# A change to a kernel

A Trainium2 kernel in raw Bass. Each change is traced through the code before it is run; then its result is given, and at the end why.

## The inputs

From the reference program:

~~~python
D_MODEL = 1024
BATCH = 1
SEQ = 256
DEPTH = 1
HEAD_DIM = 64
NSA_HEADS = 8
NSA_KV_GROUPS = 2
NSA_HPG = NSA_HEADS // NSA_KV_GROUPS
NSA_WIDTH = NSA_HEADS * HEAD_DIM
NSA_KV_COLS = NSA_KV_GROUPS * HEAD_DIM
FOX_HEADS = 8
FOX_WIDTH = FOX_HEADS * HEAD_DIM
CMP_BLOCK = 32
CMP_STRIDE = 16
CMP_HIDDEN = 256
SEL_BLOCK = 64
SEL_TOPN = 16
SEL_Q_BLOCK = 32
WINDOW = 512
Q_BLOCK = 128
N_EXPERTS = 32
TOP_K = 4
D_FF = D_MODEL
SWIGLU_LIMIT = 7.0
SWIGLU_ALPHA = 1.702
RMS_EPS = 1e-6
NEG_INF = -1e30
FORCED_SCORE = 1e9
S1 = NSA_WIDTH
S2 = S1 + 6 * NSA_KV_COLS
S3 = S2 + 3 * NSA_HEADS
S4 = S3 + 3 * FOX_WIDTH
S5 = S4 + FOX_HEADS
D_IN = S5 + 2 * D_MODEL
kernel_name = 'hybrid_nsa_fox_moe_block'
~~~

The reference program's inputs, by name, type and shape:

~~~text
x: float32 [1, 256, 1024]
g_attn: float32 [1, 1024]
w_in: float32 [1, 1024, 4896]
qn_nsa: float32 [1, 64]
kn_cmp: float32 [1, 64]
kn_sel: float32 [1, 64]
kn_win: float32 [1, 64]
pos_cmp_k: float32 [1, 32, 64]
w_ck1: float32 [1, 2048, 256]
b_ck1: float32 [1, 256]
w_ck2: float32 [1, 256, 64]
b_ck2: float32 [1, 64]
pos_cmp_v: float32 [1, 32, 64]
w_cv1: float32 [1, 2048, 256]
b_cv1: float32 [1, 256]
w_cv2: float32 [1, 256, 64]
b_cv2: float32 [1, 64]
b_nsa_gate: float32 [1, 24]
qn_fox: float32 [1, 64]
kn_fox: float32 [1, 64]
b_forget: float32 [1, 8]
w_up_nsa: float32 [1, 512, 1024]
w_up_fox: float32 [1, 512, 1024]
b_merge: float32 [1, 2048]
w_out: float32 [1, 1024, 1024]
g_mlp: float32 [1, 1024]
w_router: float32 [1, 1024, 32]
b_router: float32 [1, 32]
w_e_gate: float32 [1, 32, 1024, 1024]
b_e_gate: float32 [1, 32, 1024]
w_e_up: float32 [1, 32, 1024, 1024]
b_e_up: float32 [1, 32, 1024]
w_e_down: float32 [1, 32, 1024, 1024]
b_e_down: float32 [1, 32, 1024]
~~~

## The kernel

This version passes the check below. Parts that the changes do not touch are left out, as marked.

~~~python
from contextlib import ExitStack
import concourse.bass as bass
from concourse import mybir
ALU = mybir.AluOpType
ACT = mybir.ActivationFunctionType
F32 = mybir.dt.float32
I32 = mybir.dt.int32
AX = mybir.AxisListType
P = 128
T = 256
NT = T // P
D = 1024
KD = D // P
DH = 64
DE = DH + 1
HN = 8
G = 2
HF = 8
NC = 16
CMP_BLOCK, CMP_STRIDE = 32, 16
E = 32
C = 64
ROUNDS = T // C
TOPK = 4
# ... lines 25 to 33 left out
R_GA, R_GM, R_PK, R_PV, R_BK1, R_BV1, R_BM = 0, 8, 16, 32, 48, 50, 52
R_QN, R_KC, R_KS, R_KW, R_QF, R_KF, R_ALL = 68, 69, 70, 71, 72, 73, 74
B_GATE, B_CK2, B_CV2, B_ROUTER, B_ALL = 0, 32, 96, 160, 192
def build(nc, a, out):
    with ExitStack() as ctx:
        def sb(name, shape, dt=F32):
            return ctx.enter_context(nc.sbuf_tensor(name, shape, dt))
        def sem(name):
            return ctx.enter_context(nc.semaphore(name))
        banks = [ctx.enter_context(nc.psum_tensor(f"bank{i}", [P, 512], F32)) for i in range(4)]
        bank45 = ctx.enter_context(nc.psum_tensor("bank45", [P, 2, 512], F32))
        bank67 = ctx.enter_context(nc.psum_tensor("bank67", [P, 2, 512], F32))
        PJ = [banks[0], banks[1]]
        S = [banks[2], banks[3]]
        TB = [bank45[:, 0, :], bank45[:, 1, :]]
        OB = [bank67[:, 0, :], bank67[:, 1, :]]
        ring = sb("ring", [P, SLOTS, 4096])
        x = sb("x", [P, NT, D])
        xn = sb("xn", [P, NT, D])
        hT = sb("hT", [P, KD, T])
        rows = sb("rows", [P, 4096])
        heads = sb("heads", [P, 7168])
        late = sb("late", [P, 4096])
        work = sb("work", [P, 2304])
        vrow = sb("vrow", [R_ALL, P])
        vcol = sb("vcol", [P, R_ALL])
        scaled = sb("scaled", [P, 18])
        brow = sb("brow", [1, B_ALL])
        w_c2 = sb("w_c2", [P, 2, 2, DH])
        w_r = sb("w_r", [P, KD, E])
        ident = sb("ident", [P, P])
        causal = sb("causal", [P, T])
        before = sb("before", [P, P])
        upto = sb("upto", [P, P])
        ones = sb("ones", [P, P])
# ... lines 69 to 71 left out
        cneg = sb("cneg", [P, NT, NC])
        slot_no = sb("slot_no", [P, C])
# ... lines 74 to 79 stand in the diff
        o = 0
        q_tok = tok(o, HN); o += NT * HN * DE
# ... lines 82 to 89 left out
        vs = xflat[:, 0:256].rearrange("p (t g d) -> p t g d", t=NT, g=G)
        vw = xflat[:, 256:512].rearrange("p (t g d) -> p t g d", t=NT, g=G)
        fv = xflat[:, 512:1536].rearrange("p (t h d) -> p t h d", t=NT, h=HF)
        kc_dup = xflat[:, 1536:2048].rearrange("p (t g u d) -> p t g u d", t=NT, g=G, u=2)
        vc_dup = late[:, 2048:2560].rearrange("p (t g u d) -> p t g u d", t=NT, g=G, u=2)
        e_rows = late[0:E, 0:2048].rearrange("p (m n) -> p m n", m=2)
        v_block = late[:, 2560:3072].rearrange("p (h d) -> p h d", h=HN)
        mergeT = late[:, :].rearrange("p (c t) -> p c t", t=T)
        def feat(off, n):
            return heads[0:DE, off:off + n * T].rearrange("p (h t) -> p h t", t=T)
        qT, ksT, kwT = feat(0, HN), feat(2048, G), feat(2560, G)
# ... lines 101 to 107 left out
        b_down = heads[0:E, 6144:7168]
# ... lines 109 to 119 left out
        ss = sm_(2); rr = sm_(2); minus_half = sm_(8)
# ... lines 121 to 128 left out
        lg = sm_(64, "p (t e) -> p t e", t=NT); top8 = sm_(16, "p (t e) -> p t e", t=NT)
        above = sm_(64, "p (t e) -> p t e", t=NT)
        tot = sm_(8)
# ... lines 132 to 143 left out
        equal = work[:, 256:320].rearrange("p (t e) -> p t e", t=NT)
        count = work[:, 320:384].rearrange("p (t e) -> p t e", t=NT)
        chosen = work[:, 384:448].rearrange("p (t e) -> p t e", t=NT)
        comb = work[:, 448:512].rearrange("p (t e) -> p t e", t=NT)
        hot = work[:, 512:640].rearrange("p (t s) -> p t s", t=NT)
        hotw = work[:, 640:896].rearrange("p (t u s) -> p t u s", t=NT, u=2)
        hotT = work[:, 896:1152].rearrange("p (t q) -> p t q", t=NT)
        combT = work[0:E, 1152:1408].rearrange("p (t q) -> p t q", t=NT)
        e_sel = work[0:E, 1408:1472]
        rv0 = route[:, 0:4]
        x_in, vec_in, small_in, ebias_in, bdown_in, out_sent = map(sem, (
            "x_in", "vec_in", "small_in", "ebias_in", "bdown_in", "out_sent"))
        ring_in = [sem(f"ring_in{i}") for i in range(SLOTS)]
        vrow_set, pool_step, consts_made = map(sem, ("vrow_set", "pool_step", "consts_made"))
        mean_made, inv_made = sem("mean_made"), sem("inv_made")
        v_step, a_step, v_loop_step = sem("vector_step"), sem("scalar_step"), sem("vector_loop_step")
        vec_turned, vec_kept = sem("vec_turned"), sem("vec_kept")
        xn_made, xn_turned, hT_made = sem("xn_made"), sem("xn_turned"), sem("hT_made")
        proj_done, proj_read_a, proj_read_v = sem("proj_done"), sem("proj_read_a"), sem("proj_read_v")
        gates_kept, gates_tanh, f_abs, f_exp, f_ln, f_neg = map(sem, (
            "gates_kept", "gates_tanh", "f_abs", "f_exp", "f_ln", "f_neg"))
        f_summed, f_placed = sem("f_summed"), sem("f_placed")
        kv_turned, blk_made, hid_done, hid_in, hid_tanh, hid_made = map(sem, (
            "kv_turned", "blk_made", "hid_done", "hid_in", "hid_tanh", "hid_made"))
        ck_done, ck_kept, ck_turned, ck_ready = map(sem, ("ck_done", "ck_kept", "ck_turned", "ck_ready"))
        turned, kept_a, kept_v = sem("turned"), sem("kept_a"), sem("kept_v")
        cs_done, cs_max, cs_exp, cp_made, cp_turned, cpT_made, co_done, co_kept = map(sem, (
            "cs_done", "cs_max", "cs_exp", "cp_made", "cp_turned", "cpT_made", "co_done", "co_kept"))
        s_done, s_max, p_made, p_turned, pT_made, o_done, o_kept = map(sem, (
            "s_done", "s_max", "p_made", "p_turned", "pT_made", "o_done", "o_kept"))
# ... lines 174 to 179 stand in the diff
        hotw_made, hotw_turned, hotT_made = sem("hotw_made"), sem("hotw_turned"), sem("hotT_made")
        half_done = {m: sem(f"expert_{m}_half_done") for m in ("gate", "up", "down")}
        mat_done = {m: sem(f"expert_{m}_done") for m in ("gate", "up", "down")}
        g_made, sig_made, up_read, eh_made, eh_turned, ehT_made = map(sem, (
            "g_made", "sig_made", "up_read", "eh_made", "eh_turned", "ehT_made"))
        y_kept, spread_done, added, rows_added = map(sem, (
# ... lines 186 to 219 left out
            arrives[name] = (s, n_in[s])
        freed = {"kv": (proj_done, 2), "kw": (proj_done, 4), "q": (proj_done, 6), "ck1": (hid_done, 1),
# ... lines 222 to 228 stand in the diff
        ex_half = {"gate": (0, 1), "up": (2, 3), "down": (4, 5)}
        ex_src = {"gate": "w_e_gate", "up": "w_e_up", "down": "w_e_down"}
        def col(ap, n):
# ... lines 232 to 238 stand in the diff
                for src, c0, w in pieces:
                    sp.dma_start(view[name][:, :, c0:c0 + w], src).then_inc(ring_in[slot_of[name]], 16)
            def expert_loads(e, free):
                for m in ("gate", "up", "down"):
                    src = a[ex_src[m]][0, bass.ds(e, 1)] if not isinstance(e, int) else a[ex_src[m]][0, e:e + 1]
# ... lines 244 to 250 stand in the diff
            last = [b[0] for b in BLOCKS[-SLOTS:]]
            expert_loads(0, lambda m, h: freed[last[ex_half[m][h]]])
            with sp.Fori(1, E) as it:
                expert_loads(it, lambda m, h: ((half_done if h == 0 else mat_done)[m], it))
            sp.wait_ge(route_made, 1)
# ... lines 256 to 259 left out
            sp.wait_ge(rows_added, total)
            sp.dma_start(out[0].rearrange("(t p) n -> p t n", p=P), x[:, :, :]).then_inc(out_sent, 16)
            sp.wait_ge(out_sent, 16)
        @block.gpsimd
        def _(pool):
            n = [0]
            def step(ins):
                n[0] += 1
                ins.then_inc(pool_step, 1)
                pool.wait_ge(pool_step, n[0])
            nc.gpsimd.memset(vrow[:, :], 1.0).then_inc(vrow_set, 1)
            step(nc.gpsimd.memset(minus_half, -0.5))
            step(nc.gpsimd.memset(ident[:, :], 0.0))
            nc.gpsimd.affine_select(out=ident[:, :], in_=ident[:, :], compare_op=ALU.not_equal, fill=1.0,
                                    base=0, pattern=[[-1, P]], channel_multiplier=1).then_inc(consts_made, 1)
            step(nc.gpsimd.memset(ones[:, :], 1.0))
            nc.gpsimd.affine_select(out=upto[:, :], in_=ones[:, :], compare_op=ALU.is_ge, fill=0.0,
                                    base=0, pattern=[[1, P]], channel_multiplier=-1)
            nc.gpsimd.affine_select(out=before[:, :], in_=ones[:, :], compare_op=ALU.is_gt, fill=0.0,
                                    base=0, pattern=[[1, P]], channel_multiplier=-1)
            step(nc.gpsimd.memset(causal[:, :], 0.0))
            nc.gpsimd.affine_select(out=causal[:, :], in_=causal[:, :], compare_op=ALU.is_ge, fill=NEG,
                                    base=P, pattern=[[-1, T]], channel_multiplier=1)
            nc.gpsimd.iota(t_pos[:, :], pattern=[[P, NT]], base=0, channel_multiplier=1,
# ... lines 284 to 289 stand in the diff
            nc.gpsimd.tensor_scalar(cneg[:, :, :], cmask[:, :, :], -1.0, -NEG, ALU.add, ALU.mult)
            step(nc.gpsimd.memset(spread[:, :], 0.0))
            nc.gpsimd.affine_select(out=spread[:, :].rearrange("p (h c) -> p h c", h=HN),
                                    in_=spread[:, :].rearrange("p (h c) -> p h c", h=HN),
                                    compare_op=ALU.not_equal, fill=1.0, base=0,
                                    pattern=[[0, HN], [-1, NC]], channel_multiplier=1)
            step(nc.gpsimd.memset(own_head[:, :], 1.0))
            step(nc.gpsimd.affine_select(out=own_head[:, :], in_=own_head[:, :], compare_op=ALU.is_ge, fill=0.0,
                                         base=0, pattern=[[-NC, HN]], channel_multiplier=1))
            nc.gpsimd.affine_select(out=own_head[:, :], in_=own_head[:, :], compare_op=ALU.is_ge, fill=0.0,
                                    base=NC - 1, pattern=[[NC, HN]], channel_multiplier=-1)
# ... lines 301 to 305 left out
            for g in range(G):
                nc.gpsimd.iota(ck65[:, g, DH:DE], pattern=[[0, 1]], base=CMP_BLOCK - 1, channel_multiplier=CMP_STRIDE,
                               allow_small_or_imprecise_dtypes=True)
            for g in range(G):
                nc.gpsimd.iota(ks_tok[:, :, g, DH:DE], pattern=[[P, NT], [0, 1]], base=0, channel_multiplier=1,
                               allow_small_or_imprecise_dtypes=True)
# ... lines 312 to 318 stand in the diff
        def _(act):
            n = [0]
            def step(ins):
# ... lines 322 to 342 stand in the diff
                b, t, ps = i // 2, i % 2, PJ[i % 2]
                act.wait_ge(proj_done, i + 1)
                dve_before = i if i < 10 else 10
                if i >= 2 and b < 5:
# ... lines 347 to 353 stand in the diff
                    nc.scalar.activation(vs[:, t], kv[:, 3], ACT.Copy)
                    nc.scalar.activation(sq[i % 2][:, 0:P], ps[:, 256:384], ACT.Square).then_inc(proj_read_a, 1)
                elif b == 1:
                    nc.scalar.activation(vw[:, t], ps[:, 128:256].rearrange("p (g d) -> p g d", g=G), ACT.Copy)
                    nc.scalar.activation(gates[:, t], ps[:, 256:288], ACT.Copy).then_inc(gates_kept, 1)
                    nc.scalar.activation(sq[i % 2][:, 0:P], ps[:, 0:128], ACT.Square).then_inc(proj_read_a, 1)
                    if t == 1:
# ... lines 361 to 364 left out
                        nc.scalar.activation(fb[:, :, :], fa[:, :, :], ACT.Exp, scale=-1.0).then_inc(f_exp, 1)
# ... lines 366 to 369 left out
                else:
                    nc.scalar.activation(sq[i % 2], ps[:, :], ACT.Square).then_inc(proj_read_a, 1)
# ... lines 372 to 374 left out
            for u in range(0, len(UNITS), 2):
# ... lines 376 to 379 left out
                if u == 4:
                    act.wait_ge(cs_max, 1)
                    nc.scalar.activation(cp, cp, ACT.Exp).then_inc(cs_exp, 1)
            for m in range(24):
# ... lines 384 to 386 left out
                nc.scalar.activation(pr[m % 2][:, 0:P], sm[m % 2][:, 0:P], ACT.Exp, bias=nmx[:, m % 2, 0:1],
                                     accum_out=sums[:, m, 0:1])
                nc.scalar.activation(pr[m % 2][:, P:384], sm[m % 2][:, P:384], ACT.Exp, bias=nmx[:, m % 2, 1:2],
                                     accum_out=sums[:, m, 1:2]).then_inc(p_made, 1)
# ... lines 391 to 394 left out
            act.wait_ge(o_done, 3)
            act.dma_start(b_down, a["b_e_down"][0]).then_inc(bdown_in, 16)
# ... lines 397 to 404 stand in the diff
            def expert(it, first):
                if not first:
                    keep_y(it)
                act.wait_ge(g_made, it + 1)
# ... lines 409 to 417 stand in the diff
        @block.vector
        def _(dve):
            n = [0]
            def step(ins):
                n[0] += 1
                ins.then_inc(v_step, 1)
                dve.wait_ge(v_step, n[0])
            n_inv = [0]
            def inv_rms(dst, src, width):
# ... lines 427 to 452 stand in the diff
                step(nc.vector.tensor_reduce(ssq[:, 0:n_heads], sq[i % 2][:, 0:n_heads * DH].rearrange("p (h d) -> p h d", d=DH),
                                             AX.X, ALU.add))
                inv_rms(rrq[:, 0:n_heads], ssq[:, 0:n_heads], DH)
                nc.vector.tensor_tensor(dst, ps[:, c0:c0 + n_heads * DH].rearrange("p (h d) -> p h d", d=DH),
                                        col(rrq[:, 0:n_heads], DH), ALU.mult).then_inc(proj_read_v, 1)
# ... lines 458 to 467 left out
            nc.vector.tensor_tensor(fb[:, :, :], fa[:, :, :], gates[:, :, 24:32], ALU.subtract).then_inc(f_neg, 1)
# ... lines 469 to 500 left out
            nc.vector.scalar_tensor_tensor(out=hflat, in0=hid_b, scalar=1.0, in1=hid_a, op0=ALU.add, op1=ALU.mult).then_inc(hid_made, 1)
# ... lines 502 to 508 left out
            nc.vector.tensor_copy(vc16, S[1][0:NC, P:2 * P]).then_inc(ck_kept, 1)
# ... lines 510 to 551 left out
            nc.vector.tensor_copy(cpT, S[1][:, 0:T].rearrange("p (t q) -> p t q", t=NT)).then_inc(cpT_made, 1)
            dve.wait_ge(co_done, 1)
            nc.vector.tensor_copy(o_nsa[:, 0, :], OB[0])
            nc.vector.tensor_copy(o_nsa[:, 1, :], OB[1]).then_inc(co_kept, 1)
# ... lines 556 to 565 left out
            def keep_pT(m):
                dve.wait_ge(p_turned, m + 1)
                nc.vector.tensor_copy(prT[m % 2], TB[m % 2][:, 0:384]).then_inc(pT_made, 1)
# ... lines 569 to 592 left out
            for mix in range(2):
                for t2 in range(2):
                    dve.wait_ge(o_turned, 2 * mix + t2 + 1)
                    nc.vector.tensor_copy(oT[mix][:, 2 * t2:2 * t2 + 2, :],
                                          (S, TB)[mix][t2][:, :].rearrange("p (k t) -> p k t", k=2)).then_inc(oT_made, 1)
            dve.wait_ge(merge_made, 16)
            for c in range(KD):
                dve.wait_ge(up_done, c + 1)
                ps = PJ[c % 2]
                step(nc.vector.scalar_tensor_tensor(out=yT[:, c, :], in0=mergeT[:, c, :], scalar=1.0, in1=ps[:, 0:T],
                                                    op0=ALU.add, op1=ALU.mult))
                step(nc.vector.scalar_tensor_tensor(out=tmp_up, in0=mergeT[:, KD + c, :], scalar=1.0, in1=ps[:, T:2 * T],
# ... lines 605 to 639 stand in the diff
                                                      in1=chosen[:, t, :], op0=ALU.add, op1=ALU.mult)
# ... lines 641 to 652 stand in the diff
                step(nc.vector.scalar_tensor_tensor(out=tot[:, 1:2], in0=tot[:, 0:1], scalar=float(C * r), in1=tot[:, 1:2],
                                                    op0=ALU.is_gt, op1=ALU.add))
# ... lines 655 to 668 stand in the diff
                    k[0] += 1
                    ins.then_inc(v_loop_step, 1)
                    dve.wait_ge(v_loop_step, it * CHAIN + k[0])
                e = it if isinstance(it, int) else it & (E - 1)
                rv = route[:, :].rearrange("p (s j) -> p s j", j=4)
                rcols = rv[:, it:it + 2, :] if isinstance(it, int) else rv[:, bass.ds(it, 2), :]
                chain(nc.vector.tensor_copy(now.rearrange("p (s j) -> p s j", j=4), rcols))
                dve.wait_ge(gathered, it + 1)
                for t in range(NT):
                    last = nc.vector.tensor_scalar(hot[:, t, :], slot_no[:, :], now[:, 4 + t:5 + t], None, ALU.is_equal)
                last.then_inc(hot_made, 1)
                if not first:
                    dve.wait_ge(hotw_turned, it)
                for t in range(NT):
# ... lines 683 to 689 stand in the diff
                dve.wait_ge(mat_done["up"], it + 1)
                nc.vector.tensor_scalar(e_u, banks[2][:, :], LIMIT, -LIMIT, ALU.min, ALU.max).then_inc(up_read, 1)
                dve.wait_ge(up_read, it + 1)
                dve.wait_ge(g_made, it + 1)
                chain(nc.vector.scalar_tensor_tensor(out=e_u, in0=e_u, scalar=1.0, in1=e_g, op0=ALU.add, op1=ALU.mult))
                dve.wait_ge(sig_made, it + 1)
                nc.vector.tensor_tensor(e_h, e_u, e_sig, ALU.mult).then_inc(eh_made, 1)
                next_sel(it, chain)
                dve.wait_ge(eh_turned, it + 1)
                nc.vector.tensor_copy(e_hT, bank45[:, 0, :].rearrange("p (k h s) -> p k h s", h=2, s=C)).then_inc(ehT_made, 1)
                keep_x(it + 1)
                assert k[0] == CHAIN
            def next_sel(it, chain):
                e1 = (it + 1) & (E - 1)
                col_e = ident[0:E, e1:e1 + 1] if isinstance(e1, int) else ident[0:E, bass.ds(e1, 1)]
                chain(nc.vector.tensor_copy(e_sel, col_e.to_broadcast([E, C])))
# ... lines 706 to 711 stand in the diff
                    dve.wait_ge(spread_done, i * 4 + j + 1)
                    ins = nc.vector.tensor_tensor(x[:, t, 512 * h:512 * h + 512], x[:, t, 512 * h:512 * h + 512],
                                                  bank67[:, j % 2, :], ALU.add)
                    if j != 2:
# ... lines 716 to 725 stand in the diff
                expert(it, False)
            add_rows(dve.value_load(total_i[0:1, 1:2], min_val=E - 1, max_val=ROUNDS * E - 1))
# ... lines 728 to 748 stand in the diff
                    pe.wait_ge(proj_read_a, i - 1)
                    pe.wait_ge(proj_read_v, min(i - 1, 10))
                wait_block(pe, name)
                w = view[name]
# ... lines 753 to 758 stand in the diff
            project(1, "kv", 512)
            project(2, "kw", 288)
# ... lines 761 to 793 left out
            mm(OB[0][:, 8:16], upto[:, :], fb[:, 1, :], start=False, stop=True).then_inc(f_summed, 1)
# ... lines 795 to 799 left out
            mm(S[1][:, 0:P], spread[:, :], vc16, start=True, stop=True).then_inc(ck_turned, 1)
# ... lines 801 to 897 left out
            for c in range(KD):
                if c >= 2:
                    pe.wait_ge(y_made, c - 1)
                for mix, name in enumerate(("up_nsa", "up_fox")):
                    wait_block(pe, name)
                    for k in range(4):
# ... lines 904 to 943 stand in the diff
                    for t in range(NT):
                        last = mm(banks[0][:, C * k:C * k + C], xn[:, t, P * k:P * k + P], hot[:, t, :], start=(t == 0), stop=(t == NT - 1))
                last.then_inc(gathered, 1)
            def product(m, bank, lhs, it, halves=(0, 1)):
                biased = m != "down"
                for h in halves:
# ... lines 950 to 956 left out
                    for k in range(4):
                        kk = 4 * h + k
# ... lines 959 to 962 left out
            def scatter(i):
                pe.wait_ge(y_kept, i + 1)
                pe.wait_ge(hotT_made, i + 1)
                for j in range(4):
# ... lines 967 to 969 left out
                    mm(bank67[:, j % 2, :], hotT[C * h:C * h + C, t, :], e_y[C * h:C * h + C, :], start=True, stop=True).then_inc(spread_done, 1)
            def x_of(kk):
                return e_x[:, kk, :]
            def h_of(kk):
                return e_hT[:, kk % 4, kk // 4, :]
# ... lines 975 to 981 stand in the diff
                gather(it + 1)
                pe.wait_ge(hotw_made, it + 1)
                for t in range(NT):
                    last = nc.tensor.transpose(bank45[:, 1, P * t:P * t + P], hotw[:, t, :, :].rearrange("p u s -> p (u s)"), ident[:, :])
                last.then_inc(hotw_turned, 1)
                pe.wait_ge(eh_made, it + 1)
                for k in range(4):
                    last = nc.tensor.transpose(bank45[:, 0, P * k:P * k + P], e_h[:, P * k:P * k + P], ident[:, :])
# ... lines 990 to 1002 stand in the diff
_INS = ['x', 'g_attn', 'w_in', 'qn_nsa', 'kn_cmp', 'kn_sel', 'kn_win', 'pos_cmp_k', 'w_ck1', 'b_ck1', 'w_ck2', 'b_ck2',
# ... lines 1004 to 1021 left out
~~~

## The check

Each version is built for the chip and then run in the instruction-level simulator with its race detector on. The run must end, and the outputs must be finite and agree with the reference within bounds. A version can fail by a data race, a semaphore race, a deadlock, NaN or inf, wrong values, a read of memory that it has not written, or a refusal by the build. The simulator fills memory that was never written with NaN and refuses most reads of bytes that still belong to an earlier tile.

## Change 1, to the kernel above

~~~diff
--- before.py
+++ after.py
@@ -74,6 +74,8 @@
         t_pos = sb("t_pos", [P, NT])
         small = sb("small", [P, 640])
         route = sb("route", [P, (ROUNDS * E + 2) * 4])
+        in_tile = sb("in_tile", [P, NT * E])
+        round_off = sb("round_off", [P, ROUNDS])
         total_i = sb("total_i", [1, 2], I32)
         def tok(off, n):
             return rows[:, off:off + NT * n * DE].rearrange("p (t h d) -> p t h d", t=NT, h=n)
@@ -174,6 +176,7 @@
         merge_done, merge_made = sem("merge_done"), sem("merge_made")
         o_turned, oT_made, up_done, y_made, out_done, x1_made = map(sem, (
             "o_turned", "oT_made", "up_done", "y_made", "out_done", "x1_made"))
+        squared, summed, lg_moved, lg_exp, comb_made = map(sem, ("squared", "summed", "lg_moved", "lg_exp", "comb_made"))
         lg_done, sel_made, pos_done, route_made, comb_turned, combT_made, bd_done, bd_added = map(sem, (
             "lg_done", "sel_made", "pos_done", "route_made", "comb_turned", "combT_made", "bd_done", "bd_added"))
         hot_made, gathered, ex_made = sem("hot_made"), sem("gathered"), sem("ex_made")
@@ -222,7 +225,7 @@
                  "cv1": (hid_done, 2), "fk": (proj_done, 8), "fq": (proj_done, 10), "fv": (proj_done, 12)}
         for i in range(4):
             freed[f"merge{i}"] = (merge_done, 4 * i + 4)
-        freed |= {"up_nsa": (up_done, KD), "up_fox": (up_done, KD), "out0": (out_done, 1), "out1": (out_done, 2)}
+        freed |= {"up_nsa": (up_done, KD), "up_fox": (up_done, KD), "out0": (out_done, 2), "out1": (out_done, 4)}
         def wait_block(eng, name):
             s, v = arrives[name]
             eng.wait_ge(ring_in[s], v)
@@ -232,7 +235,17 @@
             return ap.unsqueeze(2).to_broadcast([ap.shape[0], ap.shape[1], n])
         @block.sync
         def _(sp):
-            sp.dma_start(x[:, :, :], a["x"][0].rearrange("(t p) n -> p t n", p=P)).then_inc(x_in, 16)
+            for t in range(NT):
+                sp.dma_start(x[:, t, :], a["x"][0, P * t:P * t + P, :]).then_inc(x_in, 16)
+            sp.wait_ge(vrow_set, 1)
+            for r0, nr, name in ((R_GA, 8, "g_attn"), (R_GM, 8, "g_mlp"), (R_BK1, 2, "b_ck1"), (R_BV1, 2, "b_cv1"),
+                                 (R_BM, 16, "b_merge")):
+                sp.dma_start(vrow[r0:r0 + nr, :], a[name][0].rearrange("(r n) -> r n", r=nr)).then_inc(vec_in, 16)
+            for r0, name in ((R_QN, "qn_nsa"), (R_KC, "kn_cmp"), (R_KS, "kn_sel"), (R_KW, "kn_win"),
+                             (R_QF, "qn_fox"), (R_KF, "kn_fox")):
+                sp.dma_start(vrow[r0:r0 + 1, 0:DH], a[name]).then_inc(vec_in, 16)
+            for r0, name in ((R_PK, "pos_cmp_k"), (R_PV, "pos_cmp_v")):
+                sp.dma_start(vrow[r0:r0 + 16, :], a[name][0].rearrange("(r u) d -> r (u d)", u=2)).then_inc(vec_in, 16)
             for i, (name, pieces, k, n) in enumerate(BLOCKS):
                 if i >= SLOTS:
                     sp.wait_ge(*freed[BLOCKS[i - SLOTS][0]])
@@ -244,7 +257,7 @@
                     src = src.rearrange("o (k p) n -> p (o k) n", p=P)
                     for h in range(2):
                         s = ex_half[m][h]
-                        sp.wait_ge(x_in, 16)
+                        sp.wait_ge(vrow_set, 1)
                         sp.wait_ge(*free(m, h))
                         sp.dma_start(ring[:, s, :].rearrange("p (k n) -> p k n", k=4),
                                      src[:, 4 * h:4 * h + 4, :]).then_inc(ring_in[s], 16)
@@ -284,6 +297,11 @@
                            allow_small_or_imprecise_dtypes=True)
             nc.gpsimd.iota(slot_no[:, :], pattern=[[1, C]], base=0, channel_multiplier=0,
                            allow_small_or_imprecise_dtypes=True)
+            nc.gpsimd.iota(round_off[:, :], pattern=[[-C, ROUNDS]], base=-1, channel_multiplier=0,
+                           allow_small_or_imprecise_dtypes=True)
+            nc.gpsimd.memset(route[:, ROUNDS * E * 4:], 0.0)
+            step(nc.gpsimd.memset(in_tile[:, :], 1.0))
+            nc.gpsimd.memset(in_tile[:, E:E + 1], 0.0)
             step(nc.gpsimd.memset(cmask[:, :, :], 1.0))
             step(nc.gpsimd.affine_select(out=cmask[:, :, :], in_=cmask[:, :, :], compare_op=ALU.is_ge, fill=0.0,
                                          base=1 - CMP_BLOCK, pattern=[[P, NT], [-CMP_STRIDE, NC]], channel_multiplier=1))
@@ -312,7 +330,7 @@
                 last = nc.gpsimd.iota(kw_tok[:, :, g, DH:DE], pattern=[[P, NT], [0, 1]], base=0, channel_multiplier=1,
                                       allow_small_or_imprecise_dtypes=True)
             last.then_inc(consts_made, 1)
-            for i, r in enumerate([rr] + [rrq[:, 0:G]] * 4 + [rrq] * 4 + [ck_r[0:NC, :]] + [rrq] * 2 + [rr]):
+            for i, r in enumerate([rr[:, 0:1], rr[:, 1:2]] + [rrq[:, 0:G]] * 4 + [rrq] * 4 + [ck_r[0:NC, :]] + [rrq] * 2 + [rr[:, 0:1], rr[:, 1:2]]):
                 pool.wait_ge(mean_made, i + 1)
                 nc.gpsimd.tensor_tensor(r, r, minus_half[0:r.shape[0], 0:r.shape[1]], ALU.pow).then_inc(inv_made, 1)
         @block.scalar
@@ -322,21 +340,20 @@
                 n[0] += 1
                 ins.then_inc(a_step, 1)
                 act.wait_ge(a_step, n[0])
-            act.wait_ge(vrow_set, 1)
-            for r0, nr, name in ((R_GA, 8, "g_attn"), (R_GM, 8, "g_mlp"), (R_BK1, 2, "b_ck1"), (R_BV1, 2, "b_cv1"),
-                                 (R_BM, 16, "b_merge")):
-                act.dma_start(vrow[r0:r0 + nr, :], a[name][0].rearrange("(r n) -> r n", r=nr)).then_inc(vec_in, 16)
-            for r0, name in ((R_PK, "pos_cmp_k"), (R_PV, "pos_cmp_v")):
-                act.dma_start(vrow[r0:r0 + 16, :], a[name][0].rearrange("(r u) d -> r (u d)", u=2)).then_inc(vec_in, 16)
-            for r0, name in ((R_QN, "qn_nsa"), (R_KC, "kn_cmp"), (R_KS, "kn_sel"), (R_KW, "kn_win"),
-                             (R_QF, "qn_fox"), (R_KF, "kn_fox")):
-                act.dma_start(vrow[r0:r0 + 1, 0:DH], a[name]).then_inc(vec_in, 16)
             for c0, w, name in ((B_GATE, 24, "b_nsa_gate"), (B_GATE + 24, 8, "b_forget"), (B_CK2, DH, "b_ck2"),
                                 (B_CV2, DH, "b_cv2"), (B_ROUTER, E, "b_router")):
                 act.dma_start(brow[:, c0:c0 + w], a[name]).then_inc(small_in, 16)
             act.dma_start(w_c2[:, 0, :, :], a["w_ck2"][0].rearrange("(c p) n -> p c n", p=P)).then_inc(small_in, 16)
             act.dma_start(w_c2[:, 1, :, :], a["w_cv2"][0].rearrange("(c p) n -> p c n", p=P)).then_inc(small_in, 16)
             act.dma_start(w_r[:, :, :], a["w_router"][0].rearrange("(k p) n -> p k n", p=P)).then_inc(small_in, 16)
+            def square_out(t):
+                return late[:, D * t:D * t + D]
+            def square_rows(t):
+                nc.scalar.activation(square_out(t), x[:, t, :],
+                                     ACT.Square, accum_out=ss[:, t:t + 1]).then_inc(squared, 1)
+            for t in range(NT):
+                act.wait_ge(x_in, 16 * (t + 1))
+                square_rows(t)
             def two(ap):
                 return ap.unsqueeze(2).to_broadcast([P, G, 2, DH])
             for i in range(12):
@@ -347,7 +364,7 @@
                     act.wait_ge(proj_read_v, dve_before - 1)
                 if b == 0:
                     if t == 0:
-                        act.wait_ge(xn_turned, 1)
+                        act.wait_ge(xn_turned, 4)
                     kv = ps[:, :].rearrange("p (j g d) -> p j g d", j=4, g=G)
                     nc.scalar.activation(kc_dup[:, t], two(kv[:, 0]), ACT.Copy)
                     nc.scalar.activation(vc_dup[:, t], two(kv[:, 1]), ACT.Copy)
@@ -397,8 +414,11 @@
             act.wait_ge(y_made, KD)
             act.dma_start(e_rows[:, 0, :], a["b_e_gate"][0]).then_inc(ebias_in, 16)
             act.dma_start(e_rows[:, 1, :], a["b_e_up"][0]).then_inc(ebias_in, 16)
-            act.wait_ge(sel_made, 1)
-            nc.scalar.activation(lg[:, :, :], lg[:, :, :], ACT.Exp).then_inc(sel_made, 1)
+            for t in range(NT):
+                act.wait_ge(summed, t + 1)
+                square_rows(t)
+            act.wait_ge(lg_moved, 1)
+            nc.scalar.activation(lg[:, :, :], lg[:, :, :], ACT.Exp).then_inc(lg_exp, 1)
             def keep_y(done):
                 act.wait_ge(mat_done["down"], done)
                 nc.scalar.activation(e_y, banks[3][:, :], ACT.Copy).then_inc(y_kept, 1)
@@ -409,9 +429,9 @@
                 nc.scalar.activation(e_sig, e_g, ACT.Sigmoid, scale=SWISH).then_inc(sig_made, 1)
                 act.wait_ge(hotw_turned, it + 1)
                 nc.scalar.activation(hotT, bank45[:, 1, 0:T].rearrange("p (t q) -> p t q", t=NT), ACT.Copy).then_inc(hotT_made, 1)
+            expert(0, True)
             act.wait_ge(route_made, 1)
             total = act.value_load(total_i[0:1, 0:1], min_val=E, max_val=ROUNDS * E)
-            expert(0, True)
             with act.Fori(1, total) as it:
                 expert(it, False)
             keep_y(total)
@@ -427,26 +447,25 @@
                 nc.vector.tensor_scalar(dst, src, 1.0 / width, EPS, ALU.mult, ALU.add).then_inc(mean_made, 1)
                 n_inv[0] += 1
                 dve.wait_ge(inv_made, n_inv[0])
-            def norm_rows(made):
+            def norm_row_tile(t, made):
+                inv_rms(rr[:, t:t + 1], ss[:, t:t + 1], D)
+                nc.vector.tensor_scalar(xn[:, t, :], x[:, t, :], rr[:, t:t + 1], None, ALU.mult).then_inc(made, 1)
+            def keep_hT(gain_col, bank_list, base):
                 for t in range(NT):
-                    step(nc.vector.tensor_tensor_reduce(xn[:, t, :], x[:, t, :], x[:, t, :], 1.0, 0.0,
-                                                        ALU.mult, ALU.add, ss[:, t:t + 1]))
-                inv_rms(rr, ss, D)
-                for t in range(NT):
-                    nc.vector.tensor_scalar(xn[:, t, :], x[:, t, :], rr[:, t:t + 1], None, ALU.mult).then_inc(made, 1)
-            def keep_hT(gain_col, bank_list, turned_sem, base):
-                for j in range(4):
-                    dve.wait_ge(turned_sem, base + 1)
-                    nc.vector.tensor_tensor(hT[:, 2 * j:2 * j + 2, :], bank_list[j][:, :].rearrange("p (k t) -> p k t", k=2),
-                                            col(vcol[:, gain_col + 2 * j:gain_col + 2 * j + 2], T), ALU.mult).then_inc(hT_made, 1)
-            dve.wait_ge(x_in, 16)
-            norm_rows(xn_made)
+                    for j in range(2):
+                        dve.wait_ge(xn_turned, base + 2 * t + j + 1)
+                        nc.vector.tensor_tensor(hT[:, 4 * j:4 * j + 4, P * t:P * t + P],
+                                                bank_list[2 * t + j][:, :].rearrange("p (k q) -> p k q", k=4),
+                                                col(vcol[:, gain_col + 4 * j:gain_col + 4 * j + 4], P), ALU.mult).then_inc(hT_made, 1)
+            for t in range(NT):
+                dve.wait_ge(squared, t + 1)
+                norm_row_tile(t, xn_made)
             dve.wait_ge(vec_turned, 1)
             step(nc.vector.tensor_copy(vcol[:, :], TB[0][:, 0:R_ALL]))
             nc.vector.tensor_scalar(scaled[:, 0:16], vcol[:, R_BM:R_BM + 16], 0.5, None, ALU.mult)
             nc.vector.tensor_scalar(scaled[:, 16:17], vcol[:, R_QN:R_QN + 1], SCALE, None, ALU.mult)
             nc.vector.tensor_scalar(scaled[:, 17:18], vcol[:, R_QF:R_QF + 1], SCALE, None, ALU.mult).then_inc(vec_kept, 1)
-            keep_hT(R_GA, [PJ[0], PJ[1], S[0], S[1]], xn_turned, 0)
+            keep_hT(R_GA, [PJ[0], PJ[1], S[0], S[1]], 0)
             def head_norm(i, c0, n_heads, dst):
                 ps = PJ[i % 2]
                 dve.wait_ge(proj_read_a, i + 1)
@@ -605,35 +624,39 @@
                                                     op0=ALU.add, op1=ALU.mult))
                 nc.vector.tensor_tensor(yT[:, c, :], yT[:, c, :], tmp_up, ALU.add).then_inc(y_made, 1)
                 dve.wait_ge(y_made, c + 1)
-            dve.wait_ge(out_done, 2)
-            for t in range(NT):
+            for t in range(NT):
+                dve.wait_ge(out_done, 3 + t)
                 for h in range(2):
-                    step(nc.vector.scalar_tensor_tensor(out=x[:, t, 512 * h:512 * h + 512], in0=(S, TB)[t][h][:, :], scalar=0.5,
-                                                        in1=x[:, t, 512 * h:512 * h + 512], op0=ALU.mult, op1=ALU.add))
-            norm_rows(x1_made)
-            keep_hT(R_GM, [PJ[0], PJ[1], OB[0], OB[1]], xn_turned, 1)
-            dve.wait_ge(lg_done, 1)
-            step(nc.vector.tensor_copy(lg[:, :, :], TB[0][:, 0:64].rearrange("p (t e) -> p t e", t=NT)))
+                    last = nc.vector.scalar_tensor_tensor(out=x[:, t, 512 * h:512 * h + 512], in0=(S, TB)[t][h][:, :], scalar=0.5,
+                                                          in1=x[:, t, 512 * h:512 * h + 512], op0=ALU.mult, op1=ALU.add)
+                last.then_inc(summed, 1)
+            for t in range(NT):
+                dve.wait_ge(squared, NT + t + 1)
+                norm_row_tile(t, x1_made)
+            keep_hT(R_GM, [PJ[0], PJ[1], OB[0], OB[1]], 4)
+            logits = TB[0][:, 0:64].rearrange("p (t e) -> p t e", t=NT)
+            dve.wait_ge(lg_done, 2)
+            step(nc.vector.tensor_copy(lg[:, :, :], logits))
             for t in range(NT):
                 last = nc.vector.max(top8[:, t, :], lg[:, t, :])
             step(last)
-            for t in range(NT):
-                step(nc.vector.tensor_scalar(above[:, t, :], lg[:, t, :], top8[:, t, 3:4], None, ALU.is_gt))
-                step(nc.vector.tensor_reduce(tot[:, t:t + 1], above[:, t, :], AX.X, ALU.add))
-                step(nc.vector.tensor_scalar(tot[:, 2 + t:3 + t], tot[:, t:t + 1], -1.0, float(TOPK), ALU.mult, ALU.add))
-                step(nc.vector.tensor_scalar(equal[:, t, :], lg[:, t, :], top8[:, t, 3:4], None, ALU.is_equal))
-                step(nc.vector.tensor_tensor_scan(count[:, t, :], ones[:, 0:E], equal[:, t, :], 0.0, ALU.mult, ALU.add))
-                step(nc.vector.scalar_tensor_tensor(out=count[:, t, :], in0=count[:, t, :], scalar=tot[:, 2 + t:3 + t],
-                                                    in1=equal[:, t, :], op0=ALU.is_le, op1=ALU.mult))
-                step(nc.vector.tensor_tensor(chosen[:, t, :], above[:, t, :], count[:, t, :], ALU.add))
-                last = nc.vector.tensor_scalar(lg[:, t, :], lg[:, t, :], top8[:, t, 0:1], None, ALU.subtract)
-            last.then_inc(sel_made, 1)
-            dve.wait_ge(sel_made, 2)
-            step(nc.vector.tensor_tensor(comb[:, :, :], lg[:, :, :], chosen[:, :, :], ALU.mult))
-            step(nc.vector.tensor_reduce(tot[:, 4:6], comb[:, :, :], AX.X, ALU.add))
+            fourth = top8[:, :, TOPK - 1:TOPK].to_broadcast([P, NT, E])
+            nc.vector.tensor_tensor(equal, lg[:, :, :], fourth, ALU.is_equal)
+            step(nc.vector.tensor_tensor(above[:, :, :], lg[:, :, :], fourth, ALU.is_gt))
+            nc.vector.tensor_tensor(lg[:, :, :], lg[:, :, :], top8[:, :, 0:1].to_broadcast([P, NT, E]), ALU.subtract).then_inc(lg_moved, 1)
+            step(nc.vector.tensor_reduce(tot[:, 0:2], above[:, :, :], AX.X, ALU.add))
+            nc.vector.tensor_scalar(tot[:, 2:4], tot[:, 0:2], -1.0, float(TOPK), ALU.mult, ALU.add)
+            step(nc.vector.tensor_tensor_scan(work[:, 320:384], in_tile[:, :], work[:, 256:320], 0.0, ALU.mult, ALU.add))
+            step(nc.vector.tensor_tensor(count, count, col(tot[:, 2:4], E), ALU.is_le))
+            step(nc.vector.tensor_tensor(count, count, equal, ALU.mult))
+            nc.vector.tensor_tensor(chosen, above[:, :, :], count, ALU.add).then_inc(sel_made, 1)
+            dve.wait_ge(sel_made, 1)
+            dve.wait_ge(lg_exp, 1)
+            step(nc.vector.tensor_tensor(comb, lg[:, :, :], chosen, ALU.mult))
+            step(nc.vector.tensor_reduce(tot[:, 4:6], comb, AX.X, ALU.add))
             step(nc.vector.reciprocal(tot[:, 6:8], tot[:, 4:6]))
-            nc.vector.tensor_tensor(comb[:, :, :], comb[:, :, :], col(tot[:, 6:8], E), ALU.mult).then_inc(sel_made, 1)
-            dve.wait_ge(sel_made, 3)
+            nc.vector.tensor_tensor(comb, comb, col(tot[:, 6:8], E), ALU.mult).then_inc(comb_made, 1)
+            dve.wait_ge(comb_made, 1)
             dve.wait_ge(pos_done, 1)
             for t in range(NT):
                 last = nc.vector.scalar_tensor_tensor(out=above[:, t, :], in0=TB[1][:, E * t:E * t + E], scalar=1.0,
@@ -641,12 +664,14 @@
             step(last)
             steps = ROUNDS * E
             rt = route[:, 0:steps * 4].rearrange("p (r e j) -> p r e j", r=ROUNDS, e=E)
-            nc.vector.memset(route[:, steps * 4:], 0.0)
-            for r in range(ROUNDS):
-                for t in range(NT):
-                    nc.vector.tensor_scalar(rt[:, r, :, t], above[:, t, :], -1.0 - C * r, None, ALU.add)
-                    last = nc.vector.tensor_copy(rt[:, r, :, 2 + t], comb[:, t, :])
+            for t in range(NT):
+                nc.vector.tensor_tensor(rt[:, :, :, t], above[:, t, :].unsqueeze(1).to_broadcast([P, ROUNDS, E]),
+                                        col(round_off[:, :], E), ALU.add)
+                last = nc.vector.tensor_copy(rt[:, :, :, 2 + t], comb[:, t, :].unsqueeze(1).to_broadcast([P, ROUNDS, E]))
             step(last)
+            for t in range(NT):
+                last = nc.vector.tensor_scalar(hot[:, t, :], slot_no[:, :], rv0[:, t:t + 1], None, ALU.is_equal)
+            last.then_inc(hot_made, 1)
             step(nc.vector.tensor_reduce(tot[:, 0:1], TB[1][:, 2 * E:3 * E], AX.X, ALU.max))
             step(nc.vector.tensor_scalar(tot[:, 1:2], tot[:, 0:1], float(C), None, ALU.is_gt))
             for r in range(2, ROUNDS):
@@ -655,14 +680,9 @@
             step(nc.vector.tensor_scalar(tot[:, 2:3], tot[:, 1:2], float(E), float(E), ALU.mult, ALU.add))
             step(nc.vector.tensor_scalar(tot[:, 3:4], tot[:, 2:3], -1.0, None, ALU.add))
             nc.vector.tensor_copy(total_i[:, :], tot[0:1, 2:4]).then_inc(route_made, 1)
+            step(nc.vector.tensor_copy(e_sel, ident[0:E, 0:1].to_broadcast([E, C])))
             dve.wait_ge(comb_turned, 1)
-            nc.vector.tensor_copy(combT, OB[0][0:E, 0:T].rearrange("p (t q) -> p t q", t=NT)).then_inc(combT_made, 1)
-            dve.wait_ge(bd_done, 1)
-            for t in range(NT):
-                for h in range(2):
-                    last = nc.vector.tensor_tensor(x[:, t, 512 * h:512 * h + 512], x[:, t, 512 * h:512 * h + 512],
-                                                   banks[2 * t + h][:, :], ALU.add)
-            last.then_inc(bd_added, 1)
+            nc.vector.tensor_copy(combT, bank45[0:E, 1, T:2 * T].rearrange("p (t q) -> p t q", t=NT)).then_inc(combT_made, 1)
             def expert(it, first):
                 k = [0]
                 def chain(ins):
@@ -683,7 +703,9 @@
                     last = nc.vector.tensor_scalar(hotw[:, t, :, :], slot_no[:, :].unsqueeze(1).to_broadcast([P, 2, C]),
                                                    now[:, t:t + 1], now[:, 2 + t:3 + t], ALU.is_equal, ALU.mult)
                 last.then_inc(hotw_made, 1)
-                if not first:
+                if first:
+                    add_biases()
+                else:
                     add_rows(it - 1)
                 dve.wait_ge(mat_done["gate"], it + 1)
                 nc.vector.tensor_scalar(e_g, banks[1][:, :], LIMIT, None, ALU.min).then_inc(g_made, 1)
@@ -706,6 +728,13 @@
             def keep_x(i):
                 dve.wait_ge(gathered, i + 1)
                 nc.vector.tensor_tensor(e_x, banks[0][:, :].rearrange("p (k s) -> p k s", s=C), col(vcol[:, R_GM:R_GM + KD], C), ALU.mult).then_inc(ex_made, 1)
+            def add_biases():
+                for t in range(NT):
+                    dve.wait_ge(bd_done, t + 1)
+                    for h in range(2):
+                        last = nc.vector.tensor_tensor(x[:, t, 512 * h:512 * h + 512], x[:, t, 512 * h:512 * h + 512],
+                                                       bank67[:, h, :], ALU.add)
+                    last.then_inc(bd_added, 1)
             def add_rows(i):
                 for j in range(4):
                     t, h = j // 2, j % 2
@@ -716,10 +745,6 @@
                         ins.then_inc(rows_added if j == 3 else added, 1)
             dve.wait_ge(route_made, 1)
             total = dve.value_load(total_i[0:1, 0:1], min_val=E, max_val=ROUNDS * E)
-            for t in range(NT):
-                last = nc.vector.tensor_scalar(hot[:, t, :], slot_no[:, :], rv0[:, t:t + 1], None, ALU.is_equal)
-            last.then_inc(hot_made, 1)
-            step(nc.vector.tensor_copy(e_sel, ident[0:E, 0:1].to_broadcast([E, C])))
             keep_x(0)
             expert(0, True)
             with dve.Fori(1, total) as it:
@@ -728,21 +753,20 @@
         @block.tensor
         def _(pe):
             mm = nc.tensor.matmul
-            def turn_rows(bank_list):
-                for j in range(4):
-                    for k in range(2):
-                        for t in range(NT):
-                            last = nc.tensor.transpose(bank_list[j][:, 256 * k + P * t:256 * k + P * t + P],
-                                                       xn[:, t, P * (2 * j + k):P * (2 * j + k) + P], ident[:, :])
-                return last
+            def turn_rows(t, bank_list):
+                for j in range(2):
+                    for k in range(4):
+                        c = P * (4 * j + k)
+                        last = nc.tensor.transpose(bank_list[2 * t + j][:, P * k:P * k + P], xn[:, t, c:c + P], ident[:, :])
+                    last.then_inc(xn_turned, 1)
             pe.wait_ge(consts_made, 1)
             pe.wait_ge(vec_in, 16 * 13)
             nc.tensor.transpose(TB[0][:, 0:R_ALL], vrow[:, :], ident[0:R_ALL, 0:R_ALL]).then_inc(vec_turned, 1)
-            pe.wait_ge(xn_made, NT)
-            turn_rows([PJ[0], PJ[1], S[0], S[1]]).then_inc(xn_turned, 1)
+            for t in range(NT):
+                pe.wait_ge(xn_made, t + 1)
+                turn_rows(t, [PJ[0], PJ[1], S[0], S[1]])
             pe.wait_ge(hT_made, 4)
             pe.wait_ge(consts_made, 2)
-            pe.wait_ge(small_in, 16 * 8)
             def project(i, name, n):
                 ps, t = PJ[i % 2], i % 2
                 if i >= 2:
@@ -753,6 +777,7 @@
                 for k in range(KD):
                     last = mm(ps[:, 0:n], hT[:, k, P * t:P * t + P], w[:, k, :], start=(k == 0), stop=(k == KD - 1))
                 if name == "kw":
+                    pe.wait_ge(small_in, 16 * 8)
                     last = mm(ps[:, 256:288], ones[0:1, :], brow[:, 0:32], start=False, stop=True, skip_group_check=True)
                 last.then_inc(proj_done, 1)
             project(0, "kv", 512)
@@ -904,40 +929,30 @@
                         last = mm(PJ[c % 2][:, T * mix:T * mix + T], view[name][:, k, P * c:P * c + P], oT[mix][:, k, :],
                                   start=(k == 0), stop=(k == 3))
                 last.then_inc(up_done, 1)
+            pe.wait_ge(y_made, KD)
             for half in range(2):
                 wait_block(pe, f"out{half}")
-                for k in range(4):
-                    kk = 4 * half + k
-                    pe.wait_ge(y_made, KD)
-                    for t in range(NT):
-                        for h in range(2):
+                for t in range(NT):
+                    for h in range(2):
+                        for k in range(4):
+                            kk = 4 * half + k
                             last = mm((S, TB)[t][h][:, :], yT[:, kk, P * t:P * t + P], view[f"out{half}"][:, k, 512 * h:512 * h + 512],
-                                      start=(kk == 0), stop=(kk == KD - 1), skip_group_check=True)
-                last.then_inc(out_done, 1)
-            pe.wait_ge(x1_made, NT)
-            turn_rows([PJ[0], PJ[1], OB[0], OB[1]]).then_inc(xn_turned, 1)
-            pe.wait_ge(hT_made, 8)
-            for t in range(NT):
+                                      start=(kk == 0), stop=(kk == KD - 1))
+                    last.then_inc(out_done, 1)
+            for t in range(NT):
+                pe.wait_ge(x1_made, t + 1)
+                turn_rows(t, [PJ[0], PJ[1], OB[0], OB[1]])
+            for t in range(NT):
+                pe.wait_ge(hT_made, 6 + 2 * t)
                 for k in range(KD):
                     mm(TB[0][:, E * t:E * t + E], hT[:, k, P * t:P * t + P], w_r[:, k, :], start=(k == 0), stop=False)
-                last = mm(TB[0][:, E * t:E * t + E], ones[0:1, :], brow[:, B_ROUTER:B_ROUTER + E], start=False, stop=True)
-            last.then_inc(lg_done, 1)
+                mm(TB[0][:, E * t:E * t + E], ones[0:1, :], brow[:, B_ROUTER:B_ROUTER + E], start=False, stop=True).then_inc(lg_done, 1)
             pe.wait_ge(sel_made, 1)
             mm(TB[1][:, 0:E], before[:, :], chosen[:, 0, :], start=True, stop=True)
             mm(TB[1][:, E:2 * E], ones[:, :], chosen[:, 0, :], start=True, stop=False)
             mm(TB[1][:, E:2 * E], before[:, :], chosen[:, 1, :], start=False, stop=True)
             mm(TB[1][:, 2 * E:3 * E], ones[:, :], chosen[:, 0, :], start=True, stop=False)
             mm(TB[1][:, 2 * E:3 * E], ones[:, :], chosen[:, 1, :], start=False, stop=True).then_inc(pos_done, 1)
-            pe.wait_ge(sel_made, 3)
-            for t in range(NT):
-                last = nc.tensor.transpose(OB[0][0:E, P * t:P * t + P], comb[:, t, :], ident[:, :])
-            last.then_inc(comb_turned, 1)
-            pe.wait_ge(combT_made, 1)
-            pe.wait_ge(bdown_in, 16)
-            for t in range(NT):
-                for h in range(2):
-                    last = mm(banks[2 * t + h][:, :], combT[:, t, :], b_down[:, 512 * h:512 * h + 512], start=True, stop=True)
-            last.then_inc(bd_done, 1)
             def gather(i):
                 pe.wait_ge(hot_made, i + 1)
                 for k in range(KD):
@@ -975,7 +990,9 @@
             def expert(it, first):
                 pe.wait_ge(ex_made, it + 1)
                 product("gate", banks[1], x_of, it, (0,))
-                if not first:
+                if first:
+                    bias_rows()
+                else:
                     scatter(it - 1)
                 product("gate", banks[1], x_of, it, (1,))
                 product("up", banks[2], x_of, it)
@@ -990,13 +1007,25 @@
                 last.then_inc(eh_turned, 1)
                 pe.wait_ge(ehT_made, it + 1)
                 product("down", banks[3], h_of, it)
-            pe.wait_ge(bd_added, 1)
+            def bias_rows():
+                pe.wait_ge(combT_made, 1)
+                pe.wait_ge(bdown_in, 16)
+                for t in range(NT):
+                    if t:
+                        pe.wait_ge(bd_added, t)
+                    for h in range(2):
+                        last = mm(bank67[:, h, :], combT[:, t, :], b_down[:, 512 * h:512 * h + 512], start=True, stop=True)
+                    last.then_inc(bd_done, 1)
+            gather(0)
+            pe.wait_ge(comb_made, 1)
+            pe.wait_ge(route_made, 1)
+            for t in range(NT):
+                last = nc.tensor.transpose(bank45[0:E, 1, T + P * t:T + P * t + P], comb[:, t, :], ident[:, :])
+            last.then_inc(comb_turned, 1)
             pe.wait_ge(ebias_in, 32)
-            pe.wait_ge(route_made, 1)
+            expert(0, True)
             total = pe.value_load(total_i[0:1, 0:1], min_val=E, max_val=ROUNDS * E)
             last_step = pe.value_load(total_i[0:1, 1:2], min_val=E - 1, max_val=ROUNDS * E - 1)
-            gather(0)
-            expert(0, True)
             with pe.Fori(1, total) as it:
                 expert(it, False)
             scatter(last_step)
~~~

### Trace

1. The diff, in order.
- Buffers: `in_tile` [128, 64] and `round_off` [128, 4] are added, 272 bytes per partition.
- Semaphores: `squared, summed, lg_moved, lg_exp, comb_made` are added.
- `freed["out0"/"out1"]` become `out_done` 2 and 4.
- Sync: `x` arrives in two DMAs on `x_in`; the 13 vector loads move here from ACT; the expert loads wait `vrow_set`.
- Pool: writes `round_off`, the tail of `route` and `in_tile`; the pow list now has one column of `rr` per tile.
- ACT: `square_rows(t)` writes `late[:, D*t:D*t+D]` and `ss[:, t]`, at the start and again after the `e_rows` DMAs. `xn_turned` wait is 4; `lg_exp` replaces a count of `sel_made`; `expert(0)` precedes the `route_made` wait.
- DVE: per-tile norm, `keep_hT` by tile, `summed`, batched top-k, routing by broadcast, early `hot` and `e_sel`, `combT` from bank 5, `add_biases` through `bank67`.
- PE: per-tile `turn_rows`, regrouped output matmuls, `lg_done` twice, early `gather(0)`, `bias_rows` inside expert 0.

2. Counts of the norm. First use: `squared` 1, 2, then `xn_made` 1, 2. PE turns tile 0 into PJ[0], PJ[1] and tile 1 into S[0], S[1], with `xn_turned` 1 to 4. `keep_hT(…, 0)` waits 1, 2, 3, 4 and raises `hT_made` to 4. Second use: `squared` 3, 4 are waited as `NT + t + 1`; base 4 gives waits 5 to 8 and `hT_made` 5 to 8. The router matmuls wait 6 and 8, so both halves j of tile t are ready. Pool's list has 2+4+4+1+2+2 = 15 entries where 13 stood, and `inv_rms` is called once more per norm. These close.

3. Start loads. The vector loads number 5+6+2 = 13, and PE waits `16 * 13`: full count. `x_in` differs: DMA 0 and DMA 1 each add 16, and ACT waits `16 * (t + 1)`. Can the wait for 16 be met by a mixture? The Trainium skill's DMA page says two DMAs in flight on one semaphore can fill a lower threshold from the later one's early completions, and completion is not FIFO per issuing engine. No wait separates the two. On silicon 16 does not prove that tile 0 has landed. Both are on one queue with the same shape; whether the detector reports it depends on how it models increments on one queue. This stays open as a possible fault of kind C.

4. The first `square_rows`. It writes `late[:, 0:2048]`; `vc_dup` sits at 2048 to 2559 and is written later by ACT itself. The input `x` is read only. No clash in the printed lines.

5. The second `square_rows`. Who else holds `late[:, 0:2048]` at that time? The view is `e_rows = late[0:E, 0:2048].rearrange("p (m n) -> p m n", m=2)`, so `e_rows[:, 0, :]` is `late[0:32, 0:1024]` and `e_rows[:, 1, :]` is `late[0:32, 1024:2048]`. ACT issues, after `act.wait_ge(y_made, KD)`:
`act.dma_start(e_rows[:, 0, :], a["b_e_gate"][0]).then_inc(ebias_in, 16)` and the same for `b_e_up`.
Next on ACT come `act.wait_ge(summed, t + 1)` and `square_rows(t)`, with output `square_out(t)` = `late[:, D * t:D * t + D]`. For t=0 this is `late[0:128, 0:1024]`, covering all of `e_rows[:, 0, :]`; for t=1 it covers all of `e_rows[:, 1, :]`.

6. Is the DMA ordered before the square? `summed` comes from DVE after `out_done` 3 + t, which PE raises after the `out` matmuls. PE waits `y_made` and the ring blocks there, never `ebias_in`. The only printed wait on `ebias_in` is `pe.wait_ge(ebias_in, 32)`, after `gather(0)` and the combination transposes, far later. The issuing queue does not help: ACT passes on after issue, and the Trainium skill's DMA page gives the completion semaphore as the ordering. So a DMA write and an ACT write touch the same 32 partitions by 1024 columns with nothing between them, twice.

7. Does any ordering rescue the data? If the DMA lands first, the squares of the residual overwrite the biases before experts read them; `product` has `biased = m != "down"`, and `e_sel` is the one-column selector over 32 rows, though its matmul line is left out. If the DMA lands last the values survive, but the write pair is still unordered. The `mergeT` readers are safe: `y_made` 8 precedes both, so the clash is with the DMA alone.

8. Output projection. Half 0: `out_done` 1, 2; half 1: 3, 4. DVE waits 3 for tile 0 (banks 2, 3) and 4 for tile 1 (banks 4, 5). Each of the four groups has its own bank, `start` at kk=0 only, so interleaving clears no other group's bits. While DVE reads banks 2, 3, PE writes banks 4, 5: no collision. `freed` at 2 and 4 agrees.

9. Routing. `equal` and `above` read `lg` before the in-place subtraction on the same engine; ACT's exp waits `lg_moved`, DVE waits `lg_exp`. The scan over 64 columns has `in_tile[:, 32]` = 0, so the state at column 32 is `equal` alone: a restart per tile. `round_off[r]` = -1 - 64r matches the old constant. PE reads `chosen` after `sel_made` 1. Bank 5 is read by DVE until `route_made`, and PE's transposes into it wait `route_made`. This closes.

10. Expert 0. `gather(0)` writes bank 0 after `hT_made` 8, and `hot_made` 1 comes from the early block. `hot` is rewritten in expert 0 only after `gathered` 1. `bias_rows` writes banks 6, 7, DVE adds and raises `bd_added` 1, then PE writes tile 1; the second `bd_added` precedes DVE's `g_made` and hence `eh_made`, which PE waits before the first down product and the scatter. `e_sel` is written under a `step` before `combT_made`, which PE waits before `expert(0)`'s second half; for the first half `ex_made` 1 comes later on DVE too. ACT's `expert(0)` needs `g_made` 1 and `hotw_turned` 1, neither of which waits on ACT. No cycle.

11. Weighing. The certain fault is in steps 5 and 6: the expert-bias DMAs and the squares both write `late[0:32, 0:2048]` unordered on every schedule. The shared `x_in` threshold is earlier but depends on how the detector treats two DMAs of one queue. If the detector missed the overlap, wrong values would follow by step 7. The forecast is a data race on `late` between the bias loads and the second squaring.

Verdict before the run: it fails with a data race (chance of passing: 4 in 100).

### Result

The version failed with a semaphore race.

~~~text
SemaphoreRace: Activation (I-297) waits for semaphore $100 x_in >= 16, which can be met by SP (I-52) (incremented it to 16) and also by SP (I-53) (incremented it to 32): on hardware the wait may pass after either.
~~~

## Trying a fix

Step 3 found this fault: Activation's wait for `x_in` >= 16 can be met by SP I-52 or I-53, the two tile DMAs. Each needs its own semaphore. Steps 5 and 6 add the `late` overlap: the `e_rows` DMAs must follow the second squares.

~~~diff
--- before.py
+++ after.py
@@ -156,4 +156,5 @@
         x_in, vec_in, small_in, ebias_in, bdown_in, out_sent = map(sem, (
             "x_in", "vec_in", "small_in", "ebias_in", "bdown_in", "out_sent"))
+        x_tile_in = [x_in, sem("x_in1")]
         ring_in = [sem(f"ring_in{i}") for i in range(SLOTS)]
         vrow_set, pool_step, consts_made = map(sem, ("vrow_set", "pool_step", "consts_made"))
@@ -237,5 +238,5 @@
         def _(sp):
             for t in range(NT):
-                sp.dma_start(x[:, t, :], a["x"][0, P * t:P * t + P, :]).then_inc(x_in, 16)
+                sp.dma_start(x[:, t, :], a["x"][0, P * t:P * t + P, :]).then_inc(x_tile_in[t], 16)
             sp.wait_ge(vrow_set, 1)
             for r0, nr, name in ((R_GA, 8, "g_attn"), (R_GM, 8, "g_mlp"), (R_BK1, 2, "b_ck1"), (R_BV1, 2, "b_cv1"),
@@ -353,5 +354,5 @@
                                      ACT.Square, accum_out=ss[:, t:t + 1]).then_inc(squared, 1)
             for t in range(NT):
-                act.wait_ge(x_in, 16 * (t + 1))
+                act.wait_ge(x_tile_in[t], 16)
                 square_rows(t)
             def two(ap):
@@ -413,9 +414,10 @@
             act.dma_start(b_down, a["b_e_down"][0]).then_inc(bdown_in, 16)
             act.wait_ge(y_made, KD)
+            for t in range(NT):
+                act.wait_ge(summed, t + 1)
+                square_rows(t)
+            act.wait_ge(squared, 2 * NT)
             act.dma_start(e_rows[:, 0, :], a["b_e_gate"][0]).then_inc(ebias_in, 16)
             act.dma_start(e_rows[:, 1, :], a["b_e_up"][0]).then_inc(ebias_in, 16)
-            for t in range(NT):
-                act.wait_ge(summed, t + 1)
-                square_rows(t)
             act.wait_ge(lg_moved, 1)
             nc.scalar.activation(lg[:, :, :], lg[:, :, :], ACT.Exp).then_inc(lg_exp, 1)
~~~

Each tile's wait for 16 now counts one DMA alone. The bias DMAs start only after `squared` reaches 4, so both squares have left `late`, and PE's wait for `ebias_in` 32 still comes later, so no cycle arises. One more semaphore is needed. The remaining risk is a fault that the early stop hid, in left-out users of `late` or in the reordered routing and expert 0; the printed counts close, which makes a pass likely. Chance of passing: 77 in 100.

The patched version passed the check.

The run confirms that one semaphore per `x` tile clears the report; the patched version was not run on a chip. The patch cures the shared count. No run tested the `e_rows` hunk alone. It gives up the overlap of the bias loads with the second squaring. "must follow the second squares" is too strong: destinations in columns that nothing else holds at that time would also do. "Each needs its own semaphore" is too strong as well: one semaphore would do if the second DMA were issued only after the first one's 16 had arrived, or if both squares waited for 32.

## Why change 1 failed

`x_in` reaches 32 from two DMAs with no wait between them, so the wait for 32 is a full total and the wait for 16 is partial. The Trainium skill's DMA page has each engine add its own +1, with completion not FIFO per issuing engine. A chip could square tile 0 before it has all landed. Before the change one DMA fed `x_in`, so 16 was its full count.

The trace in hindsight. Step 3 cited the right rule, then left the fault open because "whether the detector reports it depends on how it models increments on one queue". Same queue and same shape were allowed to weigh against the page it had just cited, which denies FIFO completion per issuing engine. The check also lists a semaphore race among the failures.

Step 11 then ranked by supposed certainty and put `late` first, although the `x_in` wait comes far earlier and is equally unordered on every schedule.

Steps 5 and 6 stand as a second fault by the code, but no run reported it. The patched version does not have it: the two bias DMAs are issued only after `act.wait_ge(squared, 2 * NT)`, when both second squares have completed.

Step 10 says that neither `g_made` 1 nor `hotw_turned` 1 waits on ACT. Taken literally this is false: DVE waits for `lg_exp` before the first, and PE for `ebias_in` 32 before the second. ACT's lines for both stand before its `expert(0, True)`, so these waits close no cycle.

To carry over. Where several DMAs share a semaphore, check every wait below the full total. The increments of a DMA that the wait does not count can help to meet it, even on one queue, unless they are ordered after the wait or after the increments that the wait counts.
